# A change to a kernel

A Trainium2 kernel in raw Bass. Each change is traced through the code before it is run; then its result is given, and at the end why.

## The inputs

From the reference program:

~~~python
D_MODEL = 2048
BATCH = 1
SEQ = 256
DEPTH = 1
HEAD_DIM = 64
N_MIXERS = 4
GROUP_WIDTH = D_MODEL // N_MIXERS
N_HEADS = GROUP_WIDTH // HEAD_DIM
NSA_KV_HEADS = 2
NSA_GQA = N_HEADS // NSA_KV_HEADS
CMP_LEN = 32
CMP_STRIDE = 16
SLC_LEN = 64
SLC_TOP = 16
WINDOW = 512
FORCE_BONUS = 1.0e3
N_BUCKETS = 32
MAX_DISTANCE = 1024
CONV_W = 3
CHUNK = 128
Q_BLOCK = 128
D_FF = -(-8 * D_MODEL // (3 * 256)) * 256
NEG_INF = -1.0e30
A_Q_COLS = N_HEADS * HEAD_DIM
A_KV_COLS = 6 * NSA_KV_HEADS * HEAD_DIM
A_GATE_COLS = 3 * N_HEADS
B_COLS = 3 * GROUP_WIDTH
C_COLS = 2 * GROUP_WIDTH
D_COLS = 3 * GROUP_WIDTH
SPLIT_POINTS = (A_Q_COLS, A_Q_COLS + A_KV_COLS, A_Q_COLS + A_KV_COLS + A_GATE_COLS, A_Q_COLS + A_KV_COLS + A_GATE_COLS + B_COLS, A_Q_COLS + A_KV_COLS + A_GATE_COLS + B_COLS + C_COLS)
W_IN_COLS = SPLIT_POINTS[-1] + D_COLS
CHUNK_2 = 64
D_PLE = 256
EPS = 1e-6
POOL_WIDTH = D_MODEL // 2
POOL_WINDOWS = (2, 4, 8, 16)
POOL_GROUPS = len(POOL_WINDOWS)
def setup_inputs(seed=0):
    out = dict(first_inputs(seed))
    for name, value in second_inputs(seed + 1).items():
        if name != "x":
            out[name + "_2"] = value
    return out
def setup_inputs(seed=0):
    import zlib
    import numpy as np
    out = dict(_drawn_inputs(seed))
    spreads = {}
    factors = {'q_gain': 3.347,
     'k_gain': 3.217,
     'mix_norm_gain_2': 3.833,
     'q_lat_gain_2': 8.0,
     'kv_lat_gain_2': 7.998,
     'q_norm_gain_2': 8.0,
     'k_norm_gain_2': 8.0,
     'ffn_norm_gain_2': 17.016,
     'ple_norm_gain_2': 64.0}
    for name, (base, spread) in spreads.items():
        noise = np.random.default_rng([zlib.crc32(name.encode()), seed]).standard_normal(out[name].shape)
        drawn = base * np.exp(spread * noise) if base else spread * noise
        out[name] = __import__('jax').numpy.asarray(drawn.astype(out[name].dtype))
    for name, factor in factors.items():
        out[name] = (out[name] * factor).astype(out[name].dtype)
    return out
~~~

## The kernel

This version passes the check below. Parts that the changes do not touch are left out, as marked.

~~~python
import concourse.bass as bass
from concourse import mybir
from contextlib import ExitStack
import math
import numpy as np
F32 = mybir.dt.float32
F32R = mybir.dt.float32r
I32 = mybir.dt.int32
U32 = mybir.dt.uint32
ALU = mybir.AluOpType
ACT = mybir.ActivationFunctionType
AX = mybir.AxisListType
P = 128
T = 256
NT = T // P
D = 2048
KD = D // P
BANK = 512
HD = 64
NH = 8
NG = 2
W_IN_COLS = 5400
A_KV = 512
A_GATE = 1280
# ... lines 25 to 27 left out
D_FF = 5632
KF = D_FF // P
CMP_LEN, CMP_STRIDE = 32, 16
N_CMP = (T - CMP_LEN) // CMP_STRIDE + 1
# ... lines 32 to 44 left out
G_Q, G_K, G_QN, G_KN, G_SGUB = 112, 113, 114, 115, 116
# ... lines 46 to 53 left out
class Signal:
    def __init__(self, nc, name):
        self.sem, self.total = nc.alloc_semaphore(name), 0
# ... lines 57 to 60 left out
class Chain:
    def __init__(self, nc, name):
        self.sem, self.n, self.eng = nc.alloc_semaphore(name), 0, None
    def on(self, eng):
        self.eng = eng
        return self
# ... lines 67 to 71 left out
    def __init__(self, source, view, rounds, last=4):
        self.source, self.view, self.rounds, self.last = source, view, rounds, last
class Ring:
# ... lines 75 to 77 left out
    def __init__(self, nc):
# ... lines 79 to 83 left out
        self.used = nc.alloc_semaphore("weights_used")
        self.fills = 0
        self.base = [0] * self.SLOTS
        self.scopes = 0
    def parts(self, ctx):
        self.scopes += 1
        sb = lambda n: ctx.enter_context(self.nc.sbuf_tensor(f"weights_{n}{self.scopes}", [P, 2, self.PIECE], F32R))
# ... lines 91 to 97 left out
    def fill(self, sp, stream, i, j, fills, wait=True):
# ... lines 99 to 117 left out
    def split_hi(self, act, stream, i, j, half, skip=0):
        if half == 0:
            act.wait_ge(self.ready[j], i * 16 + (self.base[j] + 16))
        act.wait_ge(self.used, i * 8 + (2 * (self.fills + j) + half + 1))
# ... lines 122 to 131 left out
    def done(self, i, pieces):
        return i * 8 + (2 * self.fills + pieces + 2)
# ... lines 134 to 140 left out
class Kernel:
    def __init__(self, nc, a, out, tap=None):
        self.nc, self.a, self.out, self.tap = nc, a, out, tap
        sb, ps = nc.alloc_sbuf_tensor, nc.alloc_psum_tensor
        self.X = sb("residual", [P, NT, D], F32)
# ... lines 146 to 148 left out
        self.ring = Ring(nc)
        self.psum = ps("banks", [P, 8 * BANK], F32)
# ... lines 151 to 155 left out
        self.act_chain, self.dve_chain = Chain(nc, "act_chain"), Chain(nc, "dve_chain")
        self.pool_chain, self.sp_chain = Chain(nc, "pool_chain"), Chain(nc, "loads")
        self.scopes = 0
        self.minus_half = sb("minus_half", [P, 32], F32)
        self.stat = sb("statistics", [P, 32], F32)
        self.rstd = sb("rstd", [P, 32], F32)
        self.att = sb("attention_statistics", [P, 4, NT, NH], F32)
    def bank(self, b, n=BANK, off=0):
        return self.psum[:, b * BANK + off:b * BANK + off + n]
    def sem(self, name):
        return self.nc.alloc_semaphore(name)
    def block(self):
        return self.nc.Block()
    def rstd_on_pool(self, pool, n, count, extra=1.0, eps=1e-6, at=0):
        ch = self.pool_chain.on(pool)
        st, rs = self.stat[:, at:at + count], self.rstd[:, at:at + count]
        ch(pool.tensor_scalar(st, st, 1.0 / n, eps, ALU.mult, ALU.add))
        ch(pool.tensor_tensor(out=rs, in0=st, in1=self.minus_half[:, 0:count], op=ALU.pow))
        if extra != 1.0:
            ch(pool.tensor_scalar(rs, rs, extra, 0.0, ALU.mult, ALU.add))
    def turn(self, jobs, pe, act, dve, start=None):
# ... lines 177 to 215 left out
    def gain(self, row, scale_rows=P):
        return self.gT[0:scale_rows, row:row + 1]
    def turn_stage(self, jobs):
        with self.block() as block:
            @block.tensor
            def _(pe):
                self.turn(jobs, pe, None, None)
            @block.scalar
            def _(act):
                self.turn(jobs, None, act, None)
            @block.vector
            def _(dve):
                self.turn(jobs, None, None, dve)
        self.turn_close(jobs)
    def feature_jobs(self, src, dst, kc):
        jobs = []
# ... lines 232 to 235 left out
    def features(self, ctx, kc):
        self.scopes += 1
        return [ctx.enter_context(self.nc.sbuf_tensor(f"features_{n}{self.scopes}", [P, kc, T], F32R)) for n in ("hi", "lo")]
    def turn_split(self, src, hT, gains, pe, act, dve, part=None):
        tr, rd = self.turned, self.turned_read
        hi, lo = hT
        jobs = len(gains) // 2
        for j in range(jobs) if part is None else range(part * jobs // 2, (part + 1) * jobs // 2):
# ... lines 244 to 256 left out
            for i in range(2):
                k, g = 2 * j + i, gains[2 * j + i]
                ps = self.bank(b, T, i * T)
# ... lines 260 to 270 left out
    def norm_groups(self, src, groups, n):
        sq, rs = self.squares, self.rstd_ready
        with self.block() as block:
            @block.scalar
            def _(act):
                for g in range(groups):
                    last = act.activation(self.XN[:, 0, g * n:(g + 1) * n], src(0, g), ACT.Square,
                                          accum_out=self.stat[:, g:g + 1])
                last.then_inc(sq.sem, 1)
                act.wait_ge(rs.sem, rs.at(1))
                for g in range(groups):
                    act.activation(self.XN[:, 0, g * n:(g + 1) * n], src(0, g), ACT.Copy,
                                   scale=self.rstd[:, g:g + 1])
            @block.gpsimd
            def _(pool):
                pool.wait_ge(sq.sem, sq.at(2))
                self.rstd_on_pool(pool, n, NT * groups)
                pool.sem_inc(rs.sem, 1)
            @block.vector
            def _(dve):
                for g in range(groups):
                    last = dve.tensor_tensor_reduce(self.XN[:, 1, g * n:(g + 1) * n], src(1, g), src(1, g), 1.0, 0.0,
                                                    ALU.mult, ALU.add, self.stat[:, groups + g:groups + g + 1])
                last.then_inc(sq.sem, 1)
                dve.wait_ge(rs.sem, rs.at(1))
                for g in range(groups):
                    c = groups + g
                    dve.tensor_scalar(self.XN[:, 1, g * n:(g + 1) * n], src(1, g), self.rstd[:, c:c + 1], None, ALU.mult)
# ... lines 299 to 323 left out
    def linear(self, stream, following, hT, src, gains, width, evac, on, norm=None, meanwhile=None):
        ring, kc = self.ring, len(gains)
# ... lines 326 to 328 left out
        rounds = stream.rounds
# ... lines 330 to 338 left out
        with ExitStack() as ctx:
            ring.parts(ctx)
            with self.block() as block:
                @block.sync
                def _(sp):
                    ring.rest(sp, stream, following)
                @block.tensor
                def _(pe):
                    def body(i, first):
                        for c in range(per):
                            for t in range(NT):
                                pe.wait_ge(self.bank_free[t].sem, i * per + self.bank_free[t].at(c + 1))
                            for f in range(fpc):
                                for half in range(2):
# ... lines 353 to 355 left out
                                    ring.wait(pe, i, j, half)
# ... lines 357 to 364 left out
                                    last.then_inc(ring.used, 1)
# ... lines 366 to 369 left out
                    def _(pool):
                        self.rstd_of_tiles(pool, norm(0).shape[1])
                        if meanwhile is not None:
                            meanwhile(pool)
                def worker(name, split):
                    def program(eng):
                        def leave(i, c):
                            if c < 0:
                                i, c = i - 1, per - 1
                            eng.wait_ge(ring.used, ring.done(i, 2 * fpc * (c + 1)))
# ... lines 380 to 412 left out
    def setup(self, first):
# ... lines 414 to 421 left out
        with ExitStack() as ctx:
# ... lines 423 to 433 left out
            with self.block() as block:
                @block.sync
                def _(sp):
                    for to, src in loads[0::2]:
                        sp.dma_start(to, src).then_inc(gains, 16)
                    sp.dma_start(self.X[:, :, :], a["x"][0].rearrange("(t p) c -> p t c", p=P)).then_inc(tokens, 16)
                    for j in range(4):
                        self.ring.fill(sp, first, 0, j, 0, wait=False)
                    sp.wait_ge(tokens, 16)
                @block.scalar
                def _(act):
                    for to, src in loads[1::2]:
                        act.dma_start(to, src).then_inc(gains, 16)
                @block.gpsimd
                def _(pool):
                    ch = self.pool_chain.on(pool)
                    pool.memset(self.minus_half[:, :], -0.5)
                    pool.memset(self.ones[:, :], 1.0)
                    ch(pool.memset(self.ident[:, :], 0.0))
                    ch(pool.affine_select(out=self.ident[:, :], in_=self.ident[:, :], pattern=[[-1, P]],
                                          compare_op=ALU.not_equal, fill=1.0, base=0, channel_multiplier=1))
                    pool.sem_inc(made, 1)
                    pool.affine_select(out=self.tri[:, :], in_=self.ones[:, :], pattern=[[-1, P]],
                                       compare_op=ALU.is_gt, fill=0.0, base=0, channel_multiplier=1)
                @block.tensor
                def _(pe):
                    pe.wait_ge(gains, 16 * len(loads))
                    pe.wait_ge(made, 1)
                    pe.transpose(self.bank(0, G_ROWS), gin[0:G_ROWS, :], self.ident[0:G_ROWS, 0:G_ROWS])\
                        .then_inc(turned, 1)
                @block.vector
                def _(dve):
                    ch = self.dve_chain.on(dve)
                    for t in range(NT):
                        dve.sem_inc(self.bank_free[t].sem, 2)
                    dve.sem_inc(self.ring.used, 2)
                    dve.wait_ge(turned, 1)
                    ch(dve.tensor_copy(self.gT[:, :], self.bank(0, G_ROWS)))
                    dve.tensor_scalar(self.gT[:, G_Q:G_Q + 1], self.gT[:, G_Q:G_Q + 1], HD ** -0.5, None, ALU.mult)
    def rope_inputs(self, ctx):
        nc, a = self.nc, self.a
        tmp = lambda n, s, d=F32: ctx.enter_context(nc.sbuf_tensor(n, s, d))
# ... lines 476 to 482 left out
        def gpsimd(pool):
            for src, to in ((a["q_norm_gain_2"], self.gbq), (a["k_norm_gain_2"], self.gbk)):
                pool.dma_start(to[:, :], src[:, P:QKH].to_broadcast([P, 64])).then_inc(loaded, 16)
# ... lines 486 to 499 left out
            c2 = float(np.float32(two_pi - c1))
            c2 = float(np.frombuffer((np.frombuffer(np.float32(c2).tobytes(), np.uint32) & 0xFFFFF000)
# ... lines 502 to 519 left out
    def conv(self, ctx, PR):
        tmp = lambda n, s: ctx.enter_context(self.nc.sbuf_tensor(n, s, F32))
# ... lines 522 to 526 left out
        def sync(sp):
            sp.dma_start(cw[:, :, :], self.a["conv_w"].rearrange("o k c -> o (k c)")
                         .to_broadcast([P, 3 * BANK]).rearrange("p (k c) -> p k c", k=3)).then_inc(moved, 16)
# ... lines 530 to 555 left out
    def sticks_sgu(self, PR):
        nc = self.nc
        with ExitStack() as ctx:
            tmp = lambda n, s: ctx.enter_context(nc.sbuf_tensor(n, s, F32))
# ... lines 560 to 577 left out
            summed, centred, squared, rs, normed, wmasked, gmixed, gread = [self.sem("sgu_" + n) for n in (
                "summed", "centred", "squared", "rstd", "normed", "weights_masked", "mixed", "mixed_read")]
            def causal(pool, x, g):
                for lo, n in ((0, T), (G0, P)):
                    y = of(x, g)[:, lo:lo + 4 * n].rearrange("p (h t) -> p h t", h=4)
                    last = pool.affine_select(out=y, in_=y, pattern=[[0, 4], [1, n]], compare_op=ALU.is_gt,
                                              fill=0.0, base=0, channel_multiplier=-1)
                return last
            with self.block() as block:
                @block.tensor
                def _(pe):
                    for g in range(2):
                        ps = of(self.psum, g)
# ... lines 591 to 596 left out
                    for g in range(2):
                        ps = of(self.psum, g)
# ... lines 599 to 654 left out
                def _(dve):
# ... lines 656 to 667 left out
                    dve.wait_ge(rs, 1)
# ... lines 669 to 694 left out
                def _(pool):
                    ch = self.pool_chain.on(pool)
                    ch(pool.affine_select(out=wT[:, :, :], in_=wT[:, :, :], pattern=[[0, NH], [1, P]],
                                          compare_op=ALU.is_ge, fill=0.0, base=0, channel_multiplier=-1))
                    pool.sem_inc(wmasked, 1)
                    pool.wait_ge(squared, 1)
                    self.rstd_on_pool(pool, BANK, NT, eps=1e-5)
                    pool.sem_inc(rs, 1)
                    for g in range(2):
                        pool.wait_ge(sub, g + 1)
                        ch(causal(pool, L, g))
                        pool.sem_inc(mask_ready, 1)
                    for g in range(2):
                        pool.wait_ge(exped, g + 1)
                        ch(causal(pool, Z, g))
                        pool.sem_inc(amask, 1)
    def attention(self, name, branches, dv, out, work, beside):
# ... lines 712 to 722 left out
        st = self.att
        negmax, sums, inv, fac = [st[:, i] for i in range(4)]
        with self.block() as block:
# ... lines 726 to 761 left out
            def _(dve):
                ch = self.dve_chain.on(dve)
                def shift(u):
                    b, t = units[u]
                    dve.wait_ge(scored, u + 1)
                    for odd in range(2):
                        ps = self.bank(sbank[t] + odd * (t + 1), 4 * nk(u)).rearrange("p (h n) -> p h n", h=4)
# ... lines 769 to 775 left out
                for u, (b, t) in enumerate(units):
# ... lines 777 to 786 left out
                    ps = self.bank(obank[t], NH * dv).rearrange("p (h d) -> p h d", h=NH)
# ... lines 788 to 825 left out
    def nsa_inputs(self, pool):
# ... lines 827 to 831 left out
        ch = self.pool_chain.on(pool)
# ... lines 833 to 838 left out
        last = pool.memset(vec[:, T:2 * T], NEG)
        for b in range(bucket[-1] + 1):
            at = np.flatnonzero(bucket == b)
            if len(at):
                lo, n = T - 1 - int(at[-1]), len(at)
                last = pool.tensor_copy(vec[:, lo:lo + n], tabT[:, b:b + 1].to_broadcast([NH, n]))
# ... lines 845 to 852 left out
    def nsa(self, PR):
        nc, a = self.nc, self.a
        with ExitStack() as ctx:
            tmp = lambda n, s: ctx.enter_context(nc.sbuf_tensor(n, s, F32))
            biasT = tmp("distance_bias", [P, NH, T])
            qT = tmp("nsa_q", [P, 4, T])
            kT = tmp("nsa_k", [P, 4, T])
            kcT = tmp("nsa_kc", [P, NG, N_CMP])
            vc = tmp("nsa_vc", [N_CMP, NG, HD])
            gates = tmp("nsa_gates", [P, NT, 3 * NH])
# ... lines 863 to 865 left out
            with ExitStack() as c2:
                tm2 = lambda n, s: c2.enter_context(nc.sbuf_tensor(n, s, F32))
                w1, flipped, _, _ = self.nsa_views()
                w2 = self.cmp_w2
                posT = tm2("cmp_pos_turned", [P, 2, CMP_LEN])
                zT = tm2("cmp_z", [P, 2, T])[:, :, :]
                Zc = tm2("cmp_windows", [P, 2, CMP_LEN // 2, NG, N_CMP])
                flip = tm2("flip", [P, P])
                H1 = tm2("cmp_hidden", [HD, 2, NG, N_CMP])
                kc = tm2("cmp_k", [N_CMP, NG, 2, HD])
                sq = tm2("cmp_squares", [N_CMP, NG, HD])
                first, hid, second, ssq, rsd, unflipped, flip_made, windows = [self.sem("cmp_" + n) for n in (
                    "first", "hidden", "second", "squares", "rstd", "bias_unflipped", "flip_made", "windows")]
                self.turn_stage([([self.cmp_pos[:, :, :].rearrange("l a d -> l (a d)")],
# ... lines 880 to 885 stand in the diff
                        pe.wait_ge(flip_made, 1)
                        for b in range(4):
                            last = pe.matmul(self.bank(4 + b), flip[:, :],
                                             flipped[:, 2 * b:2 * b + 2, :].rearrange("p h t -> p (h t)"),
                                             start=True, stop=True)
                        last.then_inc(unflipped, 1)
                        pe.wait_ge(windows, 1)
                        for i in range(2):
                            for k in range(CMP_LEN // 2):
                                last = pe.matmul(self.bank(0, NG * N_CMP, i * NG * N_CMP)[0:HD], w1[:, i, k, :],
                                                 Zc[:, i, k].rearrange("p g n -> p (g n)"),
                                                 start=(k == 0), stop=(k == CMP_LEN // 2 - 1))
                        last.then_inc(first, 1)
                        pe.wait_ge(hid, 1)
                        for i in range(2):
                            for g in range(NG):
                                last = pe.matmul(self.bank(2, HD, (2 * i + g) * HD)[0:N_CMP],
                                                 H1[:, i, g, :], w2[:, i, :], start=True, stop=True)
                        last.then_inc(second, 1)
# ... lines 905 to 910 stand in the diff
                        act.sem_inc(hid, 1)
                    @block.vector
                    def _(dve):
                        ch = self.dve_chain.on(dve)
                        for i in range(2):
                            for g in range(NG):
                                for s in range(2):
                                    r = slice(g * HD, (g + 1) * HD)
                                    z = zT[r, i, :].rearrange("p (n k s) -> p k s n", s=2, k=CMP_STRIDE // 2)[:, :, s, :]
                                    for a in range(CMP_LEN // CMP_STRIDE):
                                        k8 = slice(a * CMP_STRIDE // 2, (a + 1) * CMP_STRIDE // 2)
                                        pos = posT[r, i, a * CMP_STRIDE + s:(a + 1) * CMP_STRIDE:2].unsqueeze(2)
                                        last = dve.tensor_tensor(Zc[s * HD:(s + 1) * HD, i, k8, g, :], z[:, :, a:a + N_CMP],
# ... lines 924 to 972 stand in the diff
                        ch(last)
                        for t in range(NT):
                            dve.tensor_reduce(self.stat[:, 8 * t:8 * t + 8],
                                              qn[:, t, :].rearrange("p (h d) -> p h d", h=NH), AX.X, ALU.add)
# ... lines 977 to 984 stand in the diff
                                              self.rstd[:, 8 * t:8 * t + 8].unsqueeze(2).to_broadcast([P, NH, HD]), ALU.mult)
# ... lines 986 to 1000 stand in the diff
                for b in range(2):
                    jobs.append(([kn[:, t, b, g].rearrange("p a d -> p (a d)") for g in range(NG) for t in range(NT)],
                                 kT[:, 2 * b:2 * b + 2, :], [(2 * T, self.gain(G_K))]))
                self.turn_stage(jobs)
            q = lambda h, t: qT[HD * (h % 2):HD * (h % 2) + HD, h // 2, t * P:(t + 1) * P]
            g = lambda h: h // (NH // NG)
            out = lambda t: PR[:, t, 0:512].rearrange("p (h d) -> p h d", h=NH)
            gate = lambda b: (lambda t: gates[:, t, b:3 * NH:3])
            with self.block() as block:
                @block.gpsimd
                def _(pool):
                    self.pool_chain.on(pool)(pool.affine_select(
                        out=gates[:, 0, 0:3 * NH:3], in_=gates[:, 0, 0:3 * NH:3], pattern=[[0, NH]],
                        compare_op=ALU.is_ge, fill=0.0, base=-(CMP_LEN - 1), channel_multiplier=1))
            first = P + CMP_LEN - 1
            cmp_bias = lambda t: (biasT[:, :, first:T:CMP_STRIDE] if t == 0 else biasT[:, :, CMP_LEN - 1:T:CMP_STRIDE])
            branches = [((N_CMP0, N_CMP), [(q, lambda h, n: kcT[HD * (h % 2):HD * (h % 2) + HD, g(h), 0:n])],
                         cmp_bias, lambda h, c, n: vc[0:n, g(h), :], gate(0))]
            all_bias = lambda t: biasT[:, :, P:T] if t == 0 else biasT[:, :, :]
            for b in range(2):
                off = A_KV + 384 + 256 * b
                branches.append(((P, T), [(q, lambda h, n, b=b: kT[HD * (h % 2):HD * (h % 2) + HD, 2 * b + g(h), 0:n])],
                                 all_bias,
                                 lambda h, c, n, off=off: PR[0:n, c, off + g(h) * HD:off + (g(h) + 1) * HD], gate(1 + b)))
            conv = self.conv(ctx, PR)
# ... lines 1026 to 1028 left out
            self.attention("nsa", branches, HD, out, (S, PT, wtmp), {"gpsimd": conv["gpsimd"], "sync": sync})
    def ffn(self, streams, following):
        nc, ring = self.nc, self.ring
        up, down = streams
        rounds = up.rounds
        with ExitStack() as ctx:
            aT = ctx.enter_context(nc.sbuf_tensor("ffn_turned", [P, KF, T], F32))
            sg, pr = self.XN[:, :, 0:BANK], self.XN[:, :, BANK:2 * BANK]
            silu, prod, turned, kept = [self.sem("ffn_" + n) for n in ("silu", "product", "turned", "kept")]
            with ExitStack() as c2:
                hT = self.features(c2, KD)
                hi, lo = hT
                gains = self.gains_of(G_FFN, KD)
                x = lambda t: self.X[:, t, :]
                chunk = lambda t, k: self.X[:, t, k * P:(k + 1) * P]
                rstd = lambda t: self.rstd[:, t:t + 1]
                ring.parts(c2)
                with self.block() as block:
                    @block.sync
                    def _(sp):
                        ring.rest(sp, up, down)
                    @block.tensor
                    def _(pe):
                        def half_round(i, m, turned=True):
                            for q in range(4):
# ... lines 1054 to 1056 left out
                                ring.wait(pe, i, j, half)
# ... lines 1058 to 1063 left out
                                last.then_inc(ring.used, 1)
# ... lines 1065 to 1083 left out
                    def _(act):
                        def gate(i):
                            act.wait_ge(ring.used, ring.done(i, 4))
# ... lines 1087 to 1107 left out
                        with act.Fori(1, rounds) as i:
# ... lines 1109 to 1113 left out
                        keep(rounds)
                    @block.vector
                    def _(dve):
                        def product(i):
                            dve.wait_ge(silu, i)
                            dve.wait_ge(ring.used, ring.done(i - 1, 8))
                            dve.wait_ge(turned, i)
                            for t in range(NT):
                                last = dve.scalar_tensor_tensor(out=pr[:, t, :], in0=self.bank(2 + t), scalar=rstd(t),
                                                                in1=sg[:, t, :], op0=ALU.mult, op1=ALU.mult)
                            last.then_inc(prod, 1)
                        def split(i, pieces):
                            for q in pieces:
                                ring.split_lo(dve, up, i, q // 2, q % 2)
                        for half in range(2):
                            self.turn_split(chunk, hT, gains, None, None, dve, half)
                            split(0, range(half, half + 1))
                        self.sum_squares(x, None, dve)
                        split(0, range(2, 8))
                        self.rstd_wait(dve)
                        with dve.Fori(1, rounds) as i:
                            split(i, range(2))
                            product(i)
                            split(i, range(2, 8))
                        product(rounds)
                    @block.gpsimd
                    def _(pool):
                        self.rstd_of_tiles(pool, D)
            self.turn_split_close(gains)
            self.norm_close()
# ... lines 1144 to 1150 stand in the diff
                @block.sync
                def _(sp):
                    ring.rest(sp, down, following)
                @block.scalar
                def _(act):
                    for n, (i, j, half) in enumerate(pieces):
                        ring.split_hi(act, down, i, j, half, skip(n))
                        act.activation(ahi[:, n % 2, :], aT[:, n, :], ACT.Copy).then_inc(a_hi, 1)
                @block.vector
                def _(dve):
                    for n, (i, j, half) in enumerate(pieces):
# ... lines 1162 to 1169 stand in the diff
                def _(pe):
                    for n, (i, j, half) in enumerate(pieces):
                        ring.wait(pe, i, j, half)
                        wh, wl = ring.piece(ring.hi, half, down), ring.piece(ring.lo, half, down)
                        for t in range(NT):
                            tok = slice(t * P, (t + 1) * P)
                            for c in range(4):
# ... lines 1177 to 1183 stand in the diff
        band = tmp("pool_band", [P, 4, T + P])
        wp = tmp("pool_w", [P, 4, 2, T])
        loaded = self.sem("pool_loaded")
        def sync(sp):
            sp.dma_start(wp[:, :, :, :].rearrange("p g k d -> p (g k) d"),
                         self.a["w_pool_2"][0].rearrange("g (k p) d -> p (g k) d", p=P)).then_inc(loaded, 16)
            sp.wait_ge(loaded, 16)
        def gpsimd(pool):
            ch = self.pool_chain.on(pool)
            for g, w in enumerate(WINDOWS):
                last = pool.memset(band[:, g, :], 1.0 / w)
            ch(last)
            for g, w in enumerate(WINDOWS):
                for t in range(w - 1):
                    last = pool.memset(band[:, g, t:t + 1], 1.0 / (t + 1))
            ch(last)
            parts = [(g, w, lo, n) for g, w in enumerate(WINDOWS) for lo, n in ((0, T), (T, P))]
            for g, w, lo, n in parts:
                v = band[:, g, lo:lo + n]
                last = pool.affine_select(out=v, in_=v, pattern=[[1, n]], compare_op=ALU.is_ge, fill=0.0,
                                          base=0, channel_multiplier=-1)
            ch(last)
            for g, w, lo, n in parts:
                v = band[:, g, lo:lo + n]
                last = pool.affine_select(out=v, in_=v, pattern=[[-1, n]], compare_op=ALU.is_ge, fill=0.0,
                                          base=w - 1, channel_multiplier=1)
# ... lines 1210 to 1215 left out
    def pool_mix(self, Z):
        nc, band, wp = self.nc, self.pool_band, self.pool_w
        with ExitStack() as ctx:
            dT = ctx.enter_context(nc.sbuf_tensor("pool_turned", [P, 4, 2, T], F32))
            diff, kept, done = [self.sem("pool_" + n) for n in ("means", "kept", "done")]
            with self.block() as block:
                @block.tensor
                def _(pe):
# ... lines 1224 to 1237 left out
                    last.then_inc(done, 1)
                @block.scalar
                def _(act):
                    act.wait_ge(diff, 1)
                    self.act_chain.on(act)(act.activation(dT[:, :, :, :].rearrange("p g c t -> p (g c t)"),
                                                          self.psum[:, 0:8 * T], ACT.Copy))
                    act.sem_inc(kept, 1)
                @block.vector
                def _(dve):
                    dve.wait_ge(done, 1)
                    for t in range(NT):
                        dve.tensor_copy(Z[:, t, 0:POOL_W], self.psum[:, (4 + 2 * t) * BANK:(6 + 2 * t) * BANK])
    def mla(self, Q, KV, Zr, M, beside):
        nc = self.nc
        with ExitStack() as ctx:
            tmp = lambda n, s: ctx.enter_context(nc.sbuf_tensor(n, s, F32))
# ... lines 1254 to 1260 left out
            with ExitStack() as c2:
                tm2 = lambda n, s: c2.enter_context(nc.sbuf_tensor(n, s, F32))
# ... lines 1263 to 1268 left out
                ssq, rsd, masked = self.sem("mla_squares"), self.sem("mla_rstd"), self.sem("mla_masked")
# ... lines 1270 to 1281 left out
                with self.block() as block:
                    @block.scalar
                    def _(act):
# ... lines 1285 to 1291 left out
                        last.then_inc(ssq, 1)
# ... lines 1293 to 1298 left out
                        last.then_inc(ssq, 1)
                        act.wait_ge(rsd, 2)
# ... lines 1301 to 1305 left out
                    def _(dve):
# ... lines 1307 to 1311 left out
                        dve.wait_ge(rsd, 1)
# ... lines 1313 to 1322 left out
                        dve.wait_ge(rsd, 2)
# ... lines 1324 to 1328 left out
                    def _(pool):
                        ch = self.pool_chain.on(pool)
                        ch(pool.memset(mask[:, :], 0.0))
                        pool.memset(mask[0:64, 64:P], NEG)
                        ch(pool.memset(mask[0:64, T + 64:T + P], NEG))
                        pool.wait_ge(ssq, 1)
                        self.rstd_on_pool(pool, QKH, 16, extra=QKH ** -0.5)
                        pool.sem_inc(rsd, 1)
                        pool.wait_ge(ssq, 2)
                        for t in range(NT):
                            k = self.stat[:, 16 + 8 * t:24 + 8 * t]
                            last = pool.tensor_scalar(k, k, kss[:, t:t + 1], 0.0, ALU.add, ALU.add)
                        ch(last)
                        self.rstd_on_pool(pool, QKH, 16, at=16)
                        pool.sem_inc(rsd, 1)
                jobs = []
# ... lines 1345 to 1363 left out
    def peer(self, following, w_pq):
# ... lines 1365 to 1367 left out
        with ExitStack() as ctx:
            tmp = lambda n, s, d=F32: ctx.enter_context(nc.sbuf_tensor(n, s, d))
# ... lines 1370 to 1385 left out
            def retrieval(dve, ch, t, part):
                bank = self.bank(4 * t + part)
                gates = gts[:, t, heads(part)]
# ... lines 1389 to 1438 left out
            with ExitStack() as c2:
                tm2 = lambda n, s, d=F32: c2.enter_context(nc.sbuf_tensor(n, s, d))
# ... lines 1441 to 1444 left out
                    def _(act):
                        for h, name in enumerate(("sub_k1_2", "sub_k2_2")):
                            act.dma_start(sk[:, h:J:2, :], a[name][0].rearrange("h n d -> n h d")).then_inc(loaded, 16)
# ... lines 1448 to 1456 left out
                    def _(pe):
                        pe.wait_ge(loaded, 32)
# ... lines 1459 to 1462 left out
                    def _(pe):
                        for t in range(NT):
                            for j in range(J):
                                last = pe.matmul(self.bank(4 * t + j // 4, P, j % 4 * P), qpT[:, j, t * P:(t + 1) * P],
                                                 skT[:, j, :], start=True, stop=True)
                                if t == 0 and j == 3:
                                    last.then_inc(scored, 1)
                    @block.gpsimd
                    def _(pool):
                        self.pool_chain.on(pool)(pool.iota(io[:, :], pattern=[[1, TOPK]], base=0, channel_multiplier=0))
                        pool.sem_inc(counted, 1)
                    @block.vector
                    def _(dve):
                        ch = self.dve_chain.on(dve)
                        dve.wait_ge(counted, 1)
                        ch(dve.tensor_copy(iof[:, :], io[:, :]))
                        dve.wait_ge(scored, 1)
                        for step in retrieval(dve, ch, 0, 0):
                            step()
                    @block.scalar
                    def _(act):
                        exponentials(act, 0, 0)
            proj = tmp("ple_projection", [P, NT, D])
            with ExitStack() as c4:
# ... lines 1487 to 1493 left out
                used, gained, xready, acted = [self.sem("expert_" + n) for n in ("row_used", "gain_loaded", "input", "activated")]
# ... lines 1495 to 1499 left out
                with self.block() as block:
                    @block.sync
                    def _(sp):
                        sp.dma_start(gb[:, :], a["ffn_norm_gain_2"].to_broadcast([P, D])).then_inc(gained, 16)
                        sp.dma_start(pin[:, :, :], a["p_2"][0, 0].rearrange("(t p) c -> p t c", p=P)).then_inc(ploaded, 16)
                        for c in range(4):
                            if c >= 2:
                                sp.wait_ge(projected, c - 1)
                            sp.dma_start(wp[:, c % 2], a["w_ple_proj_2"][0][:, c * BANK:(c + 1) * BANK]
                                         .rearrange("(k p) n -> p k n", p=P)).then_inc(wploaded[c % 2], 16)
# ... lines 1510 to 1527 left out
                    def _(pool):
                        ch_n = self.pool_chain
                        phase = 0
                        pool.sem_inc(used, NB)
                        for t in range(NT):
                            for table in ("expert_u_2", "expert_v_2"):
                                for part in range(PARTS):
                                    if table == "expert_u_2":
                                        pool.wait_ge(chosen, t * PARTS + part + 1)
                                    with pool.Fori(part * loops // PARTS, (part + 1) * loops // PARTS) as i:
                                        for b in range(NB):
                                            pool.wait_ge(used, i * NB + (phase * SLOTS + b + 1))
# ... lines 1540 to 1550 left out
                    def _(dve):
# ... lines 1552 to 1558 left out
                        def products(t, phase, lo, hi):
                            with dve.Fori(lo, hi) as i:
                                for b in range(NB):
# ... lines 1562 to 1564 left out
                                    dve.tensor_tensor_reduce(rows[:, b, :], rows[:, b, :], self.XN[:, t, :], 1.0, 0.0,
                                                             ALU.mult, ALU.add, dots[:, b:b + 1]).then_inc(used, 1)
                                dve.wait_ge(used, i * NB + (phase * SLOTS + 2 * NB))
                                dve.tensor_copy(wts[:, t, bass.ds(i * NB, NB)], dots[:, :]).then_inc(kept, 1)
                        def added(t, phase, lo, hi):
                            with dve.Fori(lo, hi) as i:
                                for b in range(NB):
                                    dve.wait_ge(gathered[b], i * 16 + 16 * (phase * loops + 1))
                                    dve.wait_ge(used, i * NB + (phase * SLOTS + NB + b))
                                    dve.scalar_tensor_tensor(out=self.X[:, t, :], in0=rows[:, b, :],
                                                             scalar=wts[:, t, bass.ds(i * NB + b, 1)],
                                                             in1=self.X[:, t, :], op0=ALU.mult, op1=ALU.add).then_inc(used, 1)
# ... lines 1577 to 1637 left out
    def ple(self, w_gate, proj):
        with ExitStack() as ctx:
            gate = ctx.enter_context(self.nc.sbuf_tensor("ple_gate", [P, NT, D], F32))
# ... lines 1641 to 1648 left out
            with self.block() as block:
                @block.vector
                def _(dve):
                    ch = self.dve_chain.on(dve)
                    for t, col in halves:
                        ch(dve.tensor_tensor(gate[:, t, col], proj[:, t, col], gate[:, t, col], ALU.mult))
                        dve.tensor_tensor(self.X[:, t, col], self.X[:, t, col], gate[:, t, col], ALU.add)\
                            .then_inc(gated, 1)
                @block.sync
                def _(sp):
                    o = self.out[0].rearrange("(t p) c -> p t c", p=P)
                    for n, (t, col) in enumerate(halves):
                        sp.wait_ge(gated, n + 1)
                        sp.dma_start(o[:, t, col], self.X[:, t, col]).then_inc(stored, 16)
                    sp.wait_ge(stored, 16 * len(halves))
    def run(self):
# ... lines 1665 to 1667 left out
        gate, up, down = kview("w_ffn_gate"), kview("w_ffn_up"), kview("w_ffn_down")
# ... lines 1669 to 1681 left out
        X, to = self.X, self.scaled_to
# ... lines 1683 to 1686 left out
        with ExitStack() as ctx:
            PR = ctx.enter_context(nc.sbuf_tensor("projections", [P, NT, W_IN_COLS], F32))
# ... lines 1689 to 1753 left out
~~~

## The check

Each version is built for the chip and then run in the instruction-level simulator with its race detector on. The run must end, and the outputs must be finite and agree with the reference within bounds. A version can fail by a data race, a semaphore race, a deadlock, NaN or inf, wrong values, a read of memory that it has not written, or a refusal by the build. The simulator fills memory that was never written with NaN and refuses most reads of bytes that still belong to an earlier tile.

## Change 1, to the kernel above

~~~diff
--- before.py
+++ after.py
@@ -880,6 +880,12 @@
                                   posT[:, :, :].rearrange("p i l -> p (i l)"), None),
                                  ([PR[:, t, A_KV + P * i:A_KV + P * (i + 1)] for i in range(2) for t in range(NT)],
                                   zT, None)])
+                qn = tm2("nsa_q_normed", [P, NT, 512])
+                kn = tm2("nsa_k_normed", [P, NT, 2, NG, 2, HD])
+                ks = tm2("nsa_k_squares", [P, NT, 2, NG, HD])
+                qk_ssq, qk_rsd = self.sem("nsa_squares"), self.sem("nsa_rstd")
+                kv = lambda t: PR[:, t, A_KV + 256:A_KV + 768].rearrange("p (b s g d) -> p b s g d", b=2, s=2, g=NG)[:, :, 0]
+                q = PR[:, :, 0:512]
                 with self.block() as block:
                     @block.tensor
                     def _(pe):
@@ -905,6 +911,7 @@
                     @block.scalar
                     def _(act):
                         ch = self.act_chain.on(act)
+                        act.activation(gates[:, :, :], PR[:, :, A_GATE:A_GATE + 24], ACT.Sigmoid)
                         act.wait_ge(first, 1)
                         ch(act.activation(H1[:, :, :, :].rearrange("p i g n -> p (i g n)"),
                                           self.bank(0, 2 * NG * N_CMP)[0:HD], ACT.Gelu_apprx_tanh))
@@ -924,49 +931,6 @@
                                                                  pos.to_broadcast([HD, CMP_STRIDE // 2, N_CMP]), ALU.add)
                         ch(last)
                         dve.sem_inc(windows, 1)
-                        dve.wait_ge(unflipped, 1)
-                        ch(dve.tensor_copy(biasT[:, :, :].rearrange("p h t -> p (h t)"), self.psum[:, 4 * BANK:8 * BANK]))
-                        dve.wait_ge(second, 1)
-                        ps = self.bank(2, 4 * HD)[0:N_CMP].rearrange("p (i g d) -> p i g d", i=2, g=NG)
-                        ch(dve.tensor_copy(vc[:, :, :], ps[:, 1]))
-                        ch(dve.tensor_copy(kc[:, :, 0, :], ps[:, 0]))
-                        ch(dve.tensor_tensor(sq[:, :, :], kc[:, :, 0, :], kc[:, :, 0, :], ALU.mult))
-                        ch(dve.tensor_reduce(self.stat[0:N_CMP, 0:NG], sq[:, :, :], AX.X, ALU.add))
-                        dve.sem_inc(ssq, 1)
-                        dve.wait_ge(rsd, 1)
-                        rb = self.rstd[0:N_CMP, 0:NG].unsqueeze(2).to_broadcast([N_CMP, NG, HD])
-                        ch(dve.tensor_tensor(kc[:, :, 0, :], kc[:, :, 0, :], rb, ALU.mult))
-                        ch(dve.tensor_copy(kc[:, :, 1, :], kc[:, :, 0, :]))
-                    @block.gpsimd
-                    def _(pool):
-                        ch = self.pool_chain.on(pool)
-                        ch(pool.memset(flip[:, :], 0.0))
-                        ch(pool.affine_select(out=flip[:, :], in_=flip[:, :], pattern=[[1, P]], compare_op=ALU.not_equal,
-                                              fill=1.0, base=1 - P, channel_multiplier=1))
-                        pool.sem_inc(flip_made, 1)
-                        pool.wait_ge(ssq, 1)
-                        st, rs = self.stat[0:N_CMP, 0:NG], self.rstd[0:N_CMP, 0:NG]
-                        ch(pool.tensor_scalar(st, st, 1.0 / HD, 1e-6, ALU.mult, ALU.add))
-                        ch(pool.tensor_tensor(out=rs, in0=st, in1=self.minus_half[0:N_CMP, 0:NG], op=ALU.pow))
-                        pool.sem_inc(rsd, 1)
-                self.turn_stage([([kc[:, g].rearrange("p a d -> p (a d)")], kcT[:, g, :], [(N_CMP, self.gain(G_K))])
-                                 for g in range(NG)])
-            with ExitStack() as c2:
-                tm2 = lambda n, s: c2.enter_context(nc.sbuf_tensor(n, s, F32))
-                qn = tm2("nsa_q_normed", [P, NT, 512])
-                kn = tm2("nsa_k_normed", [P, NT, 2, NG, 2, HD])
-                ks = tm2("nsa_k_squares", [P, NT, 2, NG, HD])
-                ssq, rsd = self.sem("nsa_squares"), self.sem("nsa_rstd")
-                with self.block() as block:
-                    @block.scalar
-                    def _(act):
-                        act.activation(gates[:, :, :], PR[:, :, A_GATE:A_GATE + 24], ACT.Sigmoid)
-                    @block.vector
-                    def _(dve):
-                        ch = self.dve_chain.on(dve)
-                        kv = lambda t: PR[:, t, A_KV + 256:A_KV + 1280 - 512 + 0].rearrange(
-                            "p (b s g d) -> p b s g d", b=2, s=2, g=NG)[:, :, 0]
-                        q = PR[:, :, 0:512]
                         ch(dve.tensor_tensor(qn[:, :, :], q, q, ALU.mult))
                         for t in range(NT):
                             last = dve.tensor_tensor(ks[:, t], kv(t), kv(t), ALU.mult)
@@ -977,8 +941,17 @@
                             last = dve.tensor_reduce(self.stat[:, 16 + 4 * t:20 + 4 * t],
                                                      ks[:, t].rearrange("p b g d -> p (b g) d"), AX.X, ALU.add)
                         ch(last)
+                        dve.sem_inc(qk_ssq, 1)
+                        dve.wait_ge(unflipped, 1)
+                        ch(dve.tensor_copy(biasT[:, :, :].rearrange("p h t -> p (h t)"), self.psum[:, 4 * BANK:8 * BANK]))
+                        dve.wait_ge(second, 1)
+                        ps = self.bank(2, 4 * HD)[0:N_CMP].rearrange("p (i g d) -> p i g d", i=2, g=NG)
+                        ch(dve.tensor_copy(vc[:, :, :], ps[:, 1]))
+                        ch(dve.tensor_copy(kc[:, :, 0, :], ps[:, 0]))
+                        ch(dve.tensor_tensor(sq[:, :, :], kc[:, :, 0, :], kc[:, :, 0, :], ALU.mult))
+                        ch(dve.tensor_reduce(self.stat[0:N_CMP, 24:24 + NG], sq[:, :, :], AX.X, ALU.add))
                         dve.sem_inc(ssq, 1)
-                        dve.wait_ge(rsd, 1)
+                        dve.wait_ge(qk_rsd, 1)
                         for t in range(NT):
                             dve.tensor_tensor(qn[:, t, :].rearrange("p (h d) -> p h d", h=NH),
                                               q[:, t, :].rearrange("p (h d) -> p h d", h=NH),
@@ -986,15 +959,29 @@
                             for b in range(2):
                                 for dup in range(2):
                                     r = self.rstd[:, 16 + 4 * t + 2 * b:18 + 4 * t + 2 * b]
-                                    last = dve.tensor_tensor(kn[:, t, b, :, dup, :], kv(t)[:, b],
-                                                             r.unsqueeze(2).to_broadcast([P, NG, HD]), ALU.mult)
-                        ch(last)
+                                    dve.tensor_tensor(kn[:, t, b, :, dup, :], kv(t)[:, b],
+                                                      r.unsqueeze(2).to_broadcast([P, NG, HD]), ALU.mult)
+                        dve.wait_ge(rsd, 1)
+                        rb = self.rstd[0:N_CMP, 24:24 + NG].unsqueeze(2).to_broadcast([N_CMP, NG, HD])
+                        ch(dve.tensor_tensor(kc[:, :, 0, :], kc[:, :, 0, :], rb, ALU.mult))
+                        ch(dve.tensor_copy(kc[:, :, 1, :], kc[:, :, 0, :]))
                     @block.gpsimd
                     def _(pool):
+                        ch = self.pool_chain.on(pool)
+                        ch(pool.memset(flip[:, :], 0.0))
+                        ch(pool.affine_select(out=flip[:, :], in_=flip[:, :], pattern=[[1, P]], compare_op=ALU.not_equal,
+                                              fill=1.0, base=1 - P, channel_multiplier=1))
+                        pool.sem_inc(flip_made, 1)
+                        pool.wait_ge(qk_ssq, 1)
+                        self.rstd_on_pool(pool, HD, 24)
+                        pool.sem_inc(qk_rsd, 1)
                         pool.wait_ge(ssq, 1)
-                        self.rstd_on_pool(pool, HD, 24)
+                        st, rs = self.stat[0:N_CMP, 24:24 + NG], self.rstd[0:N_CMP, 24:24 + NG]
+                        ch(pool.tensor_scalar(st, st, 1.0 / HD, 1e-6, ALU.mult, ALU.add))
+                        ch(pool.tensor_tensor(out=rs, in0=st, in1=self.minus_half[0:N_CMP, 0:NG], op=ALU.pow))
                         pool.sem_inc(rsd, 1)
-                jobs = []
+                jobs = [([kc[:, g].rearrange("p a d -> p (a d)")], kcT[:, g, :], [(N_CMP, self.gain(G_K))])
+                        for g in range(NG)]
                 for k in range(0, 4, 2):
                     jobs.append(([qn[:, t, kk * P:(kk + 1) * P] for kk in (k, k + 1) for t in range(NT)],
                                  qT[:, k:k + 2, :], [(2 * T, self.gain(G_Q))]))
@@ -1144,7 +1131,7 @@
             ring.close(up)
             ring.parts(ctx)
             ahi, alo = [ctx.enter_context(nc.sbuf_tensor("ffn_turned_" + n, [P, 2, T], F32R)) for n in ("hi", "lo")]
-            a_hi = self.sem("ffn_hidden_hi")
+            a_hi, applied = self.sem("ffn_hidden_hi"), self.sem("ffn_down_applied")
             pieces = [(n // 8, n % 8 // 2, n % 2) for n in range(KF)]
             skip = lambda n: 2 * (4 - down.last) if n == KF - 1 else 0
             with self.block() as block:
@@ -1162,8 +1149,8 @@
                         dve.wait_ge(a_hi, n + 1)
                         dve.tensor_tensor(alo[:, n % 2, :], aT[:, n, :], ahi[:, n % 2, :].bitcast(F32), ALU.subtract)
                         ring.split_lo(dve, down, i, j, half, skip(n))
-                    dve.wait_ge(ring.used, ring.done(down.rounds, 0))
                     for t in range(NT):
+                        dve.wait_ge(applied, t + 1)
                         self.dve_chain.on(dve)(dve.tensor_tensor(self.X[:, t, :], self.psum[:, 4 * t * BANK:4 * (t + 1) * BANK],
                                                                  self.X[:, t, :], ALU.add))
                 @block.tensor
@@ -1177,7 +1164,10 @@
                                 col = slice(c * BANK, (c + 1) * BANK)
                                 last = self.passes(pe, self.bank(4 * t + c), ahi[:, n % 2, tok], alo[:, n % 2, tok],
                                                    wh[:, 0, col], wl[:, 0, col], n == 0, n == KF - 1)
+                            if n == KF - 1 and t < NT - 1:
+                                last.then_inc(applied, 1)
                         last.then_inc(ring.used, 1 + skip(n))
+                    pe.sem_inc(applied, 1)
             ring.close(down)
     def pool_inputs(self, ctx):
         tmp = lambda n, s: ctx.enter_context(self.nc.sbuf_tensor(n, s, F32))
~~~

### Trace

1. Hunks in order.
- Hunk 1 allocates `qn`, `kn`, `ks` in the first `c2` scope, makes `qk_ssq`, `qk_rsd`, and defines `kv` and `q`.
- Hunk 2 moves the `gates` Sigmoid into the ACT program before `act.wait_ge(first, 1)`.
- Hunks 3 to 5 merge two blocks: the DVE q/k squares and reduces (`stat[:, 0:24]`) come before the bias copy, the compressed-key statistic moves to `stat`/`rstd` columns 24:26, Pool serves `qk_ssq` then `ssq`, and the `kc` turn jobs join the q/k jobs.
- Hunk 6 makes the semaphore `applied`.
- Hunk 7 replaces the DVE wait on `ring.used` by `dve.wait_ge(applied, t + 1)`.
- Hunk 8 has PE raise `applied` on the last matmul of t = 0 at n = KF-1, and by `pe.sem_inc(applied, 1)` after the loop.

2. Hunk 1, shapes and space. `qn` is 2·512·4 = 4096 bytes, `kn` 2·2·2·2·64·4 = 4096, `ks` 2·2·2·64·4 = 2048, so 10240 bytes more live beside the compression buffers. Allocations in left-out lines prevent a total. `kv(t)` takes columns 768 to 1280, 512 wide: 2·2·2·64 = 512, and the old bound `A_KV + 1280 - 512 + 0` equals 512 + 768 = 1280 as well. The slice is unchanged.

3. Names. Does the later `q = lambda h, t: ...` capture the DVE program's `q`? The rebinding stands after the `with self.block()` and the turn stage, and `first` is rebound after the same block in the same way. The programs belong to a block that has already closed by then, so the tensor `q` is used. The loop variables `g` and `a` in the DVE program are local.

4. Hunk 2. Sigmoid reads PR columns 1280 to 1304 and writes `gates`. The printed reader is the Pool `affine_select` in a later block, and attention later still. Nothing in the merged block reads or writes `gates`. The new neighbour, `act.wait_ge(first, 1)` followed by Gelu, touches bank 0 and H1, so there is no overlap.

5. DVE statistics. `ch(last)` plus `sem_inc(windows, 1)` precede the new work, so PE is not held up by it. The squares write `qn` and `ks`; `ch` on `qn` and the following `ch(last)` stand before the reduces. For t = 0, 1 the reduces write columns 0:8, 8:16, 16:20 and 20:24. `ch(last)` is before `dve.sem_inc(qk_ssq, 1)`. Pool then scales `stat[:, 0:24]` and writes `rstd[:, 0:24]`, ending on a chained operation before `qk_rsd` rises. Both tensors and `minus_half` are 32 columns wide.

6. Does the compressed statistic collide with Pool's work? DVE writes `stat[0:15, 24:26]` while Pool may be on 0:24: different bytes. Pool's second power reads `stat` 24:26 after `ssq`, writes `rstd` 24:26, and raises `rsd`. DVE reads `rstd` 0:24 after `qk_rsd` and 24:26 after `rsd`. The column ranges are disjoint and each has its own semaphore.

7. Deadlock around the merged block. Pool raises `flip_made` first, with no wait. PE takes `flip_made`, runs the bias matmuls, raises `unflipped`, then waits `windows`, already raised. Then come `first`, ACT's `hid` and PE's `second`. DVE passes `unflipped` and `second`, raises `ssq`, and waits `qk_rsd`, which Pool raises after `qk_ssq` alone. Then Pool passes `ssq` and raises `rsd`. There is no cycle.

8. `kn` writes lost their `ch(last)`. Who reads them? Only the turn stage in the following block. They are followed on the same queue by chained `kc` operations; the Trainium skill gives VectorE as strict FIFO, and the block's end stands between. In-place `qn` is overwritten only after the reduces reached `ch(last)`. PSUM banks 0, 2 and 4 to 7 have the same users as before.

9. Turn jobs. `kc` jobs have 15 source rows and sit beside 128-row jobs. The body of `turn` is left out; the printed first stage already mixes a 64-row `cmp_pos` job with 128-row jobs, so differing heights have a printed counterpart. The six destinations `kcT`, `qT` and `kT` are disjoint slices. Nothing printed shows a fault.

10. Hunks 6 to 8, by hand. KF = 44, NT = 2. For n = 0 and n = 20 the new condition `n == KF - 1` is false and only `last.then_inc(ring.used, 1 + skip(n))` acts, as before. For n = 43, t = 0: four columns go into banks 0 to 3, and the last matmul carries `applied` += 1. For t = 1: banks 4 to 7, and the last matmul carries `ring.used`. Then comes `pe.sem_inc(applied, 1)`. The final total is 2; DVE waits for 1, then 2.

11. Is `applied >= 2` proof that banks 4 to 7 are finished? The second increment is a separate instruction on PE's queue, with no wait in front of it on any matmul. The Trainium skill's PSUM page says that a semaphore increment on a trailing sequencer instruction can fire while the matmul is still in flight, because the sequencer only waits for dispatch; an increment attached to the matmul signals completion. The TensorE queue is 64 deep, so the final matmuls can be queued when the increment runs.

12. Could some other line close this? The removed line was `dve.wait_ge(ring.used, ring.done(down.rounds, 0))`; `ring.used` is attached to the final matmul, so it was a completion signal. It has gone and nothing printed in the DVE program replaces it. `a_hi` and `split_lo` concern operands, not the PSUM result. Elsewhere the printed data-carrying `sem_inc` calls follow a `ch(...)`, for example `ch(last)` before `dve.sem_inc(windows, 1)`; here there is no chain. So DVE reads `self.psum[:, 4 * t * BANK:4 * (t + 1) * BANK]` for t = 1 while PE may still write banks 4 to 7. That is an unordered PSUM read against a write, and a bank collision too.

13. Is t = 0 safe? The matmul's own increment is sound, since matmuls complete in program order, and DVE on banks 0 to 3 is disjoint from PE on 4 to 7. But the early `sem_inc` could also supply the value 1 before the t = 0 matmul completes. Then the wait for 1 can be met by either increment, and banks 0 to 3 are exposed as well. This is a semaphore-race aspect of the same fault.

14. Weighing. The merged NSA block closes on separate columns and semaphores, with unseen space as the remaining doubt. The feed-forward ending is the fault: `pe.sem_inc(applied, 1)` does not order the final matmuls before the DVE addition. The consequence is an unordered access to PSUM, with the ambiguous wait for 1 as the second form of report, and less likely a pass if the increment is treated as following the matmuls' completion. The forecast is a data race on the down-projection banks.

Verdict before the run: it fails with a data race (chance of passing: 22 in 100).

### Result

The version failed with a semaphore race.

~~~text
SemaphoreRace: DVE (I-3780) waits for semaphore $170 ffn_down_applied >= 1, which can be met by PE (I-4874) (incremented it to 1) and also by PE (I-4887) (incremented it to 2): on hardware the wait may pass after either.
~~~

## Trying a fix

Steps 11 to 13 found it. DVE I-3780 is the wait for `ffn_down_applied >= 1`; PE I-4874 is the t = 0 matmul's increment, and I-4887 is the detached `pe.sem_inc(applied, 1)`. The t = 1 addition needs the final matmul's completion, which `ring.used` carries.

~~~diff
--- before.py
+++ after.py
@@ -1151,5 +1151,8 @@
                         ring.split_lo(dve, down, i, j, half, skip(n))
                     for t in range(NT):
-                        dve.wait_ge(applied, t + 1)
+                        if t < NT - 1:
+                            dve.wait_ge(applied, t + 1)
+                        else:
+                            dve.wait_ge(ring.used, ring.done(down.rounds, 0))
                         self.dve_chain.on(dve)(dve.tensor_tensor(self.X[:, t, :], self.psum[:, 4 * t * BANK:4 * (t + 1) * BANK],
                                                                  self.X[:, t, :], ALU.add))
@@ -1168,5 +1171,4 @@
                                 last.then_inc(applied, 1)
                         last.then_inc(ring.used, 1 + skip(n))
-                    pe.sem_inc(applied, 1)
             ring.close(down)
     def pool_inputs(self, ctx):
~~~

`applied` now has one increment, on the last t = 0 matmul, so its wait has a single meaning. The t = 1 addition waits for the same `ring.used` total as before the change, attached to the final matmul. Banks 0 to 3 and 4 to 7 stay disjoint. No storage or count is added; the remaining risk is a hidden fault in the merged block, likely small. Chance of passing: 90 in 100.

The patched version passed the check.

The pass confirms that with one increment of `applied` left the wait for 1 is no longer ambiguous; the patched version was not run on a chip. The patch cures the fault. The addition for t = 0 may still start before the t = 1 matmuls have finished, and only the separate signal for t = 1 is given up. The merged compression block passed along with the patch and was not tested alone.

## Why change 1 failed

An increment that a `>=` wait did not count but that could meet it in place of a counted one is safe only when it is ordered after the wait or after the counted increments. By the PSUM page a standalone one can fire with the matmul in flight. So `pe.sem_inc(applied, 1)` is not ordered after the increment attached to the last t = 0 matmul, and nothing makes it follow DVE's wait for 1: either increment can meet that wait. Before the change one wait on `ring.used`, raised by the final matmul, protected both additions. A chip would be exposed to harm: DVE could read a bank that TensorE still writes, with stale sums or `PSUM_COLLISION` (not run).

The trace in hindsight. Step 14 went wrong in its ranking: it made "an unordered access to PSUM" the report and called the ambiguous wait only "the second form". Step 13 already had the reported fault, that "the wait for 1 can be met by either increment", and the right semaphore. What was not weighed is that this alone is the listed semaphore-race class, that it concerns the t = 0 wait, which DVE meets before the t = 1 wait, and that it needs no overlap of memory accesses.

Step 12's t = 1 access is a real ordering gap by the PSUM page, but no run reported it. The patched version does not have it, since `ring.used` orders that read. Step 13's opening, that the t = 0 increment "is sound", holds for that increment alone, and the step then corrects itself. Step 10's count of 2 increments and waits for 1 and 2 is right. Step 7 calls `windows` "already raised" when PE comes to wait for it. Nothing ensures that, but DVE raises it without waiting for another engine in this block, so the step's finding of no cycle holds.

To carry over. When a semaphore gets one increment attached to an engine instruction, such as a matmul, and a later standalone `sem_inc` on the same queue, check the lowest wait first. If the standalone increment can meet that wait in place of the attached one and is ordered neither after that wait nor after the increments that the wait counts, a semaphore race is the forecast, ahead of the memory access behind it.
